# A change to a kernel

A Trainium2 kernel in Tile. Each change is traced through the code before it is run; then its result is given, and at the end why.

## The inputs

From the reference program:

~~~python
D_MODEL = 1024
BATCH = 1
SEQ = 1024
DEPTH = 1
CHUNK = 64
CONV_WIDTH = 512
CONV_GROUPS = 8
CONV_TAPS = 3
N_HEADS = 8
HEAD_DIM = 64
ATTN_WIDTH = N_HEADS * HEAD_DIM
D_FF = 4 * D_MODEL
Q_BLOCK = 128
N_MOD = 6
EPS = 1e-6
IN_COLS = 3 * CONV_WIDTH + 3 * ATTN_WIDTH + 2 * D_MODEL
kernel_name = "hybrid_shortconv_stickbreaking_block"
_drawn_inputs = setup_inputs
def setup_inputs(seed: int = 0) -> dict:
    key = jax.random.key(seed)
    ks = jax.random.split(key, 16)
    f32 = jnp.float32
    L, D = DEPTH, D_MODEL
    def nrm(k, shape, fan_in):
        return jax.random.normal(k, shape, f32) * (fan_in ** -0.5)
    def gain(k):
        return 1.0 + 0.05 * jax.random.normal(k, (L, D), f32)
    return {
        "x": jax.random.normal(ks[0], (BATCH, SEQ, D), f32),
        "c": jax.random.normal(ks[1], (BATCH, D), f32),
        "w_ada": nrm(ks[2], (L, D, N_MOD * D), D) * 0.5,
        "b_ada": 0.01 * jax.random.normal(ks[3], (L, N_MOD * D), f32),
        "g_pre_mix": gain(ks[4]),
        "g_post_mix": gain(ks[5]),
        "g_pre_mlp": gain(ks[6]),
        "g_post_mlp": gain(ks[7]),
        "w_in": nrm(ks[8], (L, D, IN_COLS), D),
        "conv_w": nrm(ks[9], (L, CONV_TAPS, CONV_WIDTH), CONV_TAPS),
        "w_proj_conv": nrm(ks[10], (L, CONV_WIDTH, D), CONV_WIDTH),
        "w_proj_attn": nrm(ks[11], (L, ATTN_WIDTH, D), ATTN_WIDTH),
        "w_out": nrm(ks[12], (L, D, D), D),
        "w_mlp_in": nrm(ks[13], (L, D, D_FF), D),
        "w_mlp_out": nrm(ks[14], (L, D_FF, D), D_FF),
    }
def setup_inputs(seed=0):
    import zlib
    import numpy as np
    out = dict(_drawn_inputs(seed))
    spreads = {}
    factors = {'b_ada': 3.55, 'g_post_mlp': 2.777}
    for name, (base, spread) in spreads.items():
        noise = np.random.default_rng([zlib.crc32(name.encode()), seed]).standard_normal(out[name].shape)
        drawn = base * np.exp(spread * noise) if base else spread * noise
        out[name] = __import__('jax').numpy.asarray(drawn.astype(out[name].dtype))
    for name, factor in factors.items():
        out[name] = (out[name] * factor).astype(out[name].dtype)
    return out
~~~

## The kernel

This version passes the check below. Parts that the changes do not touch are left out, as marked.

~~~python
from contextlib import ExitStack
import concourse.bass as bass
import concourse.tile as tile
from concourse import mybir
from concourse._compat import with_exitstack
from concourse.masks import make_identity
F32 = mybir.dt.float32
F32R = mybir.dt.float32r
BF16 = mybir.dt.bfloat16
AF = mybir.ActivationFunctionType
ALU = mybir.AluOpType
PSUM = bass.MemoryType.PSUM
DRAM = bass.MemoryType.DRAM
P = 128
D = 1024
T = 1024
NB = T // P
KC = D // P
CW = 512
NH = 8
HD = 64
DFF = 4096
EPS = 1e-6
HALF = 512
@with_exitstack
def block_kernel(
# ... lines 27 to 29 left out
    c: bass.AP,
    w_ada: bass.AP,
    b_ada: bass.AP,
    g_pre_mix: bass.AP,
    g_post_mix: bass.AP,
    g_pre_mlp: bass.AP,
    g_post_mlp: bass.AP,
    w_in: bass.AP,
    conv_w: bass.AP,
    w_proj_conv: bass.AP,
# ... lines 40 to 44 left out
):
    nc = tc.nc
    x, out = x[0], out[0]
    w_ada, w_in, conv_w = w_ada[0], w_in[0], conv_w[0]
    w_proj_conv, w_proj_attn, w_out = w_proj_conv[0], w_proj_attn[0], w_out[0]
    w_mlp_in, w_mlp_out = w_mlp_in[0], w_mlp_out[0]
    halves = (slice(0, HALF), slice(HALF, T))
    uid = [0]
    def nm(s):
        uid[0] += 1
        return f"{s}_{uid[0]}"
    def open_pool(es, name, **kw):
        kw = {"bufs": 1, "reuse_waits": "tile", **kw}
        return es.enter_context(tc.tile_pool(name=name, **kw))
    cst = ctx.enter_context(tc.tile_pool(name="cst", bufs=1))
    wp = ctx.enter_context(tc.tile_pool(name="wp", bufs=2))
    dram = ctx.enter_context(tc.tile_pool(name="dram", bufs=1, space=DRAM))
    y_d = dram.tile([4, P, T], F32, name="y_d")
    o_d = dram.tile([4, P, T], F32, name="o_d")
    sg_d = dram.tile([2 * KC, P, T], F32, name="sg_d")
    x1_d = dram.tile([T, D], F32, name="x1_d")
    f_d = dram.tile([DFF // P, P, T], F32, name="f_d")
    mod_d = dram.tile([4, D], F32, name="mod_d")
    def bank(pool, tag, bufs=None):
        return pool.tile([P, HALF], F32, tag=tag, name=nm(tag), bufs=bufs)
    def raw_tile(shape=(P, D), tag="raw"):
        return wp.tile(list(shape), F32, tag=tag, name=nm(tag), bufs=3 if tag == "raw" else 2)
    def f(ap):
        return ap.bitcast(F32)
    def sub(o, a, b, eng):
        eng.tensor_tensor(o, a, b, op=ALU.subtract)
    def add(o, a, b, eng):
        eng.tensor_tensor(o, a, b, op=ALU.add)
    def split(src, hi, lo, eng=nc.vector):
        nc.scalar.copy(hi, src)
        sub(lo, src, f(hi), eng)
    def load_cols(w, m):
        raw = raw_tile((P, KC, P))
        nc.sync.dma_start(raw, w[:, m * P : (m + 1) * P].rearrange("(a p) n -> p a n", p=P))
        hi = wp.tile([P, KC, P], F32R, tag="wh", name=nm("wh"), bufs=2)
        lo = wp.tile([P, KC, P], F32R, tag="wl", name=nm("wl"), bufs=2)
        split(raw, hi, lo)
        return hi, lo
    def mm3(ps, pairs):
        n = len(pairs)
        for i, ((lh, ll), (rh, rl)) in enumerate(pairs):
            nc.tensor.matmul(ps, lh, rh, start=i == 0, stop=False)
            nc.tensor.matmul(ps, lh, rl, start=False, stop=False)
            nc.tensor.matmul(ps, ll, rh, start=False, stop=i == n - 1)
    def rstd_of(parts):
        r = cst.tile([P, 1], F32, tag="rstd", name=nm("rstd"), bufs=4)
        v = cst.tile([P, 1], F32, tag="var", name=nm("var"), bufs=4)
        nc.vector.scalar_tensor_tensor(
            v, parts[:, 0:1], EPS, parts[:, 1:2], op0=ALU.add, op1=ALU.add
        )
        nc.gpsimd.tensor_tensor(r, v, mhalf, op=ALU.pow)
        return r
    def sums():
        return cst.tile([P, 2], F32, tag="ss", name=nm("ss"), bufs=6)
    def gemv(acc, j, new):
        nc.gpsimd.memset(acc, 0.0)
        nc.sync.dma_start(acc[0:1, :], b_ada[:, j * D : (j + 1) * D])
        for k in range(KC):
            raw = new(k)
            nc.sync.dma_start(raw, w_ada[k * P : (k + 1) * P, j * D : (j + 1) * D])
            nc.vector.scalar_tensor_tensor(
                acc, raw, c_col[:, k : k + 1], acc, op0=ALU.mult, op1=ALU.add
            )
            yield
    def columns(acc, dst, pool, tag):
        for q in range(2):
            ps = bank(pool, tag)
            for j in range(4):
                k = q * 4 + j
                nc.tensor.transpose(ps[:, j * P : (j + 1) * P], acc[:, k * P : (k + 1) * P], ident)
            nc.vector.tensor_reduce(
                dst[:, q * 4 : q * 4 + 4], ps.rearrange("p (a b) -> p a b", b=P),
                axis=mybir.AxisListType.X, op=ALU.add,
            )
    ORDER = (1, 2, 6, 5, 7, 3, 4)
    def side_s(x11, x12, x21, x22, new, eng):
        s1, s2, s3, s4 = (new() for _ in range(4))
        add(s1, x21, x22, eng)
        sub(s2, s1, x11, eng)
        sub(s3, x11, x21, eng)
        sub(s4, x12, s2, eng)
        return {1: x11, 2: x12, 3: s4, 4: x22, 5: s1, 6: s2, 7: s3}
    def side_t(y11, y12, y21, y22, new, eng):
        t1, t2, t3, t4 = (new() for _ in range(4))
        sub(t1, y12, y11, eng)
        sub(t2, y22, t1, eng)
        sub(t3, y22, y12, eng)
        sub(t4, y21, t2, eng)
        return {1: y11, 2: y21, 3: y22, 4: t4, 5: t1, 6: t2, 7: t3}
    def parts(src, new, eng):
        hi, lo = new(), new()
        split(src, hi, lo, eng)
        return hi, lo
    def build_t(quads, yop, i, k, eng=nc.vector):
        (q11, q12), (q21, q22) = quads[k]
        src = {1: q11, 2: q21, 3: q22, 4: q21, 5: q11, 6: q22, 7: q12}[i]
        if i == 6:
            sub(q11, q12, q11, eng)
            sub(q12, q22, q12, nc.gpsimd)
            sub(q22, q22, q11, eng)
        elif i == 4:
            sub(q21, q21, q22, nc.gpsimd)
        split(src, *yop[i][k])
    def pair_factors(raw, new_f, new_r):
        xs = {1: raw[0][:, :, :P], 2: raw[1][:, :, :P]}
        def split_of(i):
            if i not in xs:
                xs.update(side_s(
                    raw[0][:, :, :P], raw[1][:, :, :P], raw[0][:, :, P:], raw[1][:, :, P:],
                    new_f, nc.gpsimd,
                ))
            return parts(xs[i], lambda: new_r(i), nc.vector)
        return split_of
    def pair_products(pool, nk, xop, yop, keep, done):
        def product(i, ps, first):
            (xh, xl), yk = xop[i], yop[i]
            for k in range(nk):
                yh, yl = yk[k]
                for j, (l, r) in enumerate(
                    ((xh[:, k, :], yh), (xh[:, k, :], yl), (xl[:, k, :], yh))
                ):
                    nc.tensor.matmul(
                        ps, l, r, start=first and k == 0 and j == 0,
                        stop=k == nk - 1 and j == 2, skip_group_check=True,
                    )
        a, b = bank(pool, "s"), bank(pool, "s")
        product(1, a, True)
        c1 = keep(a, 0, 0)
        yield 1
        product(2, b, True)
        done(0, 0, b, c1)
        yield 2
        product(6, a, False)
        c2 = keep(a, 0, 1)
        yield 6
        cc = bank(pool, "s")
        product(5, cc, True)
        yield 5
        product(7, a, False)
        c3 = keep(a, 1, 1)
        done(1, 1, cc, c3)
        yield 7
        product(3, cc, False)
        done(0, 1, cc, c2)
        yield 3
        product(4, a, False)
        done(1, 0, a, None)
        yield 4
    def pipeline(n, factors, products, first=None, tail=None, early=None):
        split_of, xop, gens, late = {}, {p: {} for p in range(n)}, {}, []
        if first:
            done, split_of[0] = first
            xop[0].update(done)
        else:
            split_of[0] = factors(0)
        rest = [i for i in ORDER if i not in xop[0]]
        if not early:
            for i in rest:
                xop[0][i] = split_of[0](i)
# ... lines 209 to 213 left out
        for at, p in enumerate(order):
# ... lines 215 to 217 left out
            if early and at == 4:
                early()
            if p not in gens:
                gens[p] = products(p, xop[p])
            late.insert(len(late) if early and at == 3 else 0, (p, next(gens[p])))
            while late and not (early and at in (2, 3)):
                q, i = late.pop(0)
                if q + 1 < n:
                    if q + 1 not in split_of:
                        split_of[q + 1] = factors(q + 1)
                    xop[q + 1][i] = split_of[q + 1](i)
                elif tail:
                    tail(i)
        for g in gens.values():
            assert next(g, None) is None
    def out_pair():
        return [raw_tile((P, 2, HALF), t) for t in ("wh", "wl")]
    def flat(t):
        return t.rearrange("p a b -> p (a b)")
    def keeper(fo):
        def keep(ps, r, half):
            nc.scalar.copy(fo[r][:, half, :], ps)
            return fo[r][:, half, :]
        return keep
    def resident(m):
        where = {1: (0, 0), 2: (4, 0), 3: (4, 1), 5: (0, 1)}
        return {
            i: [tuple(t[:, k0 + k, halves[h]] for t in m) for k in range(4)]
            for i, (k0, h) in where.items()
        }
    def column_pair(w, c0):
        raws = []
        for kk in range(2):
            r = raw_tile((P, 4, 2 * P))
            nc.sync.dma_start(
                r, w[kk * HALF : (kk + 1) * HALF, c0 : c0 + 2 * P].rearrange("(a p) n -> p a n", p=P)
            )
            raws.append(r)
        return raws
    c_col = cst.tile([P, KC], F32, name="c_col")
    cw = cst.tile([P, 4, 3], F32, name="cw")
    a1 = cst.tile([P, KC], F32, name="a1")
    b1 = cst.tile([P, KC], F32, name="b1")
    a2 = cst.tile([P, KC], F32, name="a2")
    b2 = cst.tile([P, KC], F32, name="b2")
    gcol = cst.tile([P, 2, KC], F32, name="gcol")
    with nc.allow_non_contiguous_dma(reason="small vectors"):
        nc.sync.dma_start(c_col, c.rearrange("o (k p) -> p (o k)", p=P))
        nc.sync.dma_start(gcol[:, 0, :], g_pre_mix.rearrange("o (k p) -> p (o k)", p=P))
    ident = cst.tile([P, P], F32, name="ident")
    make_identity(nc, ident)
    ones = cst.tile([P, P], F32, name="ones")
    nc.gpsimd.memset(ones, 1.0)
    mhalf = cst.tile([P, 1], F32, name="mhalf")
    nc.gpsimd.memset(mhalf, -0.5)
    dmask = cst.tile([P, T], BF16, name="dmask")
    nc.gpsimd.memset(dmask[:, : T - P], 0.0)
    nc.gpsimd.memset(dmask[:, T - P :], 1.0)
    nc.gpsimd.affine_select(
        dmask[:, T - P :], dmask[:, T - P :], pattern=[[1, P]], compare_op=ALU.is_ge,
        fill=0.0, base=0, channel_multiplier=-1,
    )
    conv_es, big, attn = ExitStack(), ExitStack(), ExitStack()
    cv = open_pool(conv_es, "cv", side="right")
    hp = open_pool(big, "hp")
    hT = (hp.tile([P, KC, T], F32R, name="hTh"), hp.tile([P, KC, T], F32R, name="hTl"))
    vp = open_pool(attn, "vp")
    vs = vp.tile([P, NB, NH, 2, HD], F32R, name="vs")
    with ExitStack() as es:
        st = open_pool(es, "st")
        pst = open_pool(es, "pst", space=PSUM)
        v0 = 3 * CW + 2 * NH * HD
        SW = 2 * P
        xs, wv, vb, turned = {}, {}, {}, {}
        begun, opened = set(), []
        bcol = cst.tile([P, 2, KC], F32, name="bcol")
        with nc.allow_non_contiguous_dma(reason="small vectors"):
            nc.sync.dma_start(bcol, b_ada[:, : 2 * D].rearrange("o (j k p) -> p (o j) k", p=P, j=2))
        accs = [cv.tile([P, D], F32, tag=t, name=nm("acc"), bufs=1) for t in ("acc", "cy")]
        mod = bank(pst, "c", 1)
        def x_block(b):
            tag = ("wl", "wh", "wl", "wh", "cu", "row", "raw", "raw")[b]
            if 4 <= b < 6:
                xt = cv.tile([P, T + 2 * (b == 4)], F32, tag=tag, name=nm("xb"), bufs=1)[:, :D]
            else:
                xt = raw_tile(tag=tag)
            nc.sync.dma_start(xt, x[b * P : (b + 1) * P, :])
            ss = sums()
            for q in range(2):
                junk = st.tile([P, HALF], F32, tag="tmp", name=nm("junk"), bufs=4)
                nc.scalar.activation(
                    junk, xt[:, halves[q]], AF.Square, scale=D**-0.5, accum_out=ss[:, q : q + 1]
                )
            nc.vector.tensor_scalar(xt, xt, rstd_of(ss), None, op0=ALU.mult)
            xs[b] = xt
        def column(s, j, n):
            c0 = 4 * s + 2 * j + n
            return mod[:, c0 : c0 + 1]
        def slab(s, j, half):
            cols, on_pe = slice(s * SW, (s + 1) * SW), (s, j, half) in ON_PE
            raw = (
                st.tile([P, 4, SW], F32, tag="wa", name=nm("wa"), bufs=3) if half
                else raw_tile((P, 4, SW))
            )
            nc.sync.dma_start(
                raw,
                w_ada[halves[half], j * D + s * SW : j * D + (s + 1) * SW].rearrange(
                    "(a p) n -> p a n", p=P
                ),
            )
            for a in range(4):
                ck = c_col[:, half * 4 + a : half * 4 + a + 1]
                if on_pe:
                    for n in range(2):
                        accumulate(column(s, j, n), raw[:, a, n * P : (n + 1) * P], ck)
                elif (s, j) not in begun:
                    nc.vector.tensor_scalar(accs[j][:, cols], raw[:, a, :], ck, None, op0=ALU.mult)
                    begun.add((s, j))
                else:
                    nc.vector.scalar_tensor_tensor(
                        accs[j][:, cols], raw[:, a, :], ck, accs[j][:, cols], op0=ALU.mult, op1=ALU.add
                    )
        def accumulate(o, l, r):
            nc.tensor.matmul(o, l, r, start=not opened, stop=True, skip_group_check=True)
            opened.append(o)
        def gains(s):
            for j in range(2):
                for n in range(2):
                    k = 2 * s + n
                    if (s, j) in begun:
                        accumulate(column(s, j, n), accs[j][:, k * P : (k + 1) * P], ones[:, 0:1])
            ks = slice(2 * s, 2 * s + 2)
            add(a1[:, ks], mod[:, 4 * s + 2 : 4 * s + 4], bcol[:, 1, ks], nc.vector)
            add(b1[:, ks], mod[:, 4 * s : 4 * s + 2], bcol[:, 0, ks], nc.vector)
            nc.vector.scalar_tensor_tensor(
                a1[:, ks], a1[:, ks], 1.0, gcol[:, 0, ks], op0=ALU.add, op1=ALU.mult
            )
        def value_rows(s):
            raw = raw_tile((P, 2, CW))
            nc.sync.dma_start(
                raw, w_in[s * SW : (s + 1) * SW, v0 : v0 + CW].rearrange("(a p) n -> p a n", p=P)
            )
            for n in range(2):
                hi, lo = wv[2 * s + n] = tuple(
                    st.tile([P, CW], F32R, name=f"wv{w}{2 * s + n}") for w in "hl"
                )
                split(raw[:, n, :], hi, lo, nc.gpsimd)
        def turn(k, blocks):
            pt = turned[k, blocks] = bank(pst, "tr", 2)
            for i, b in enumerate(blocks):
                nc.tensor.transpose(pt[:, i * P : (i + 1) * P], xs[b][:, k * P : (k + 1) * P], ident)
        def shift(k, blocks):
            n, pt = len(blocks) * P, turned.pop((k, blocks))
            t = st.tile([P, HALF], F32, tag="tmp", name=nm("tmp"), bufs=4)
            nc.scalar.activation(
                t[:, :n], pt[:, :n], AF.Identity, scale=a1[:, k : k + 1], bias=b1[:, k : k + 1]
            )
            to = slice(blocks[0] * P, blocks[0] * P + n)
            split(t[:, :n], hT[0][:, k, to], hT[1][:, k, to])
        def values(k, blocks):
            for b in blocks:
                if not k:
                    vb[b] = bank(pst, "v", 5)
                s = slice(b * P, (b + 1) * P)
                (lh, ll), (rh, rl) = (hT[0][:, k, s], hT[1][:, k, s]), wv[k]
                for i, (l, r) in enumerate(((lh, rh), (lh, rl), (ll, rh))):
                    nc.tensor.matmul(
                        vb[b], l, r, start=k == 0 and i == 0, stop=k == KC - 1 and i == 2,
                        skip_group_check=True,
                    )
                if k == KC - 1:
                    split(
                        vb[b].rearrange("p (h d) -> p h d", d=HD),
                        vs[:, b, :, 0, :], vs[:, b, :, 1, :],
                    )
        ON_PE = {(0, 0, 0), (0, 0, 1)}
        groups = {"A": (0, 1, 2, 3), "B": (4,), "C": (5, 6, 7), "a": (0, 1), "d": (2, 3), "b": (4,), "c": (5, 6, 7)}
        steps = {"x": x_block, "s": slab, "g": gains, "w": value_rows}
        def run(order):
            for step in order.split():
                what, n = step.rstrip("0123456789"), [int(d) for d in step if d.isdigit()]
                if what in steps:
                    steps[what](*n)
                else:
                    {"t": turn, "h": shift, "v": values}[what[0]](*n, groups[what[1]])
        order = """
            x0 x1 s000 x2 x3 tA0 tA1 s001 s010 s011 g0 w0 hA0 hA1 va0 vd0 x4 s100 s101 s110 s111 w1 tB0 tB1 hB0 hB1 va1 g1 vd1 tA2 tA3 hA2 hA3 vb0 vb1
            va2 vd2 tB2 tB3 hB2 hB3 va3 s200 s201 s210 s211 g2 w2 vd3 tA4 tA5 hA4 hA5 vb2 vb3
            va4 vd4 tB4 tB5 hB4 hB5 va5 s300 s301 s310 s311 g3 w3 vd5 tA6 tA7 hA6 hA7 vb4 vb5
            x5 x6 x7 va6 vd6 tB6 tB7 hB6 hB7 va7 vd7 tC0 tC1 hC0 hC1 vb6 vb7
            vc0 tC2 hC2 vc1 tC3 hC3 vc2 tC4 hC4 vc3 tC5 hC5 vc4 tC6 hC6 vc5 tC7 hC7 vc6 vc7
        """
        with tc.manual_schedule(engines={mybir.EngineType.PE, mybir.EngineType.SP}):
            run(order)
    psm_es = ExitStack()
    psm = open_pool(psm_es, "psm", bufs=3, space=PSUM)
    with nc.allow_non_contiguous_dma(reason="small vectors"):
        for k in range(4):
            nc.sync.dma_start(
                cw[:, k, :], conv_w[:, k * P : (k + 1) * P].rearrange("t p -> p t")
            )
        nc.sync.dma_start(gcol[:, 1, :], g_pre_mlp.rearrange("o (k p) -> p (o k)", p=P))
    def project(ps, w, half):
        s = halves[half]
        for k in range(KC):
            for i, (a, b) in enumerate(((0, 0), (0, 1), (1, 0))):
                nc.tensor.matmul(
                    ps, w[a][:, k, :], hT[b][:, k, s], start=k == 0 and i == 0,
                    stop=k == KC - 1 and i == 2, skip_group_check=True,
                )
            yield k
    with ExitStack() as es:
        at = open_pool(es, "at")
        pat = open_pool(es, "pat", space=PSUM)
        q0, k0 = 3 * CW, 3 * CW + NH * HD
        r = [slice(0, HD), slice(HD, P)]
        qkl = {}
        def queries(p):
            qs = [at.tile([P, T], F32R, tag="qs", name=nm("qs"), bufs=3) for _ in range(2)]
            qkl[p] = [qs]
            def use(half, ps):
                s = halves[half]
                for e in range(2):
                    nc.scalar.activation(qs[e][r[e], s], ps[r[e]], AF.Copy, scale=HD**-0.5)
                    nc.vector.scalar_tensor_tensor(
                        qs[e][r[1 - e], s], ps[r[e]], HD**-0.5, f(qs[e][r[e], s]),
                        op0=ALU.mult, op1=ALU.subtract,
                    )
            return use
        def keys(p):
            ks = [at.tile([P, T], F32R, tag="ks", name=nm("ks"), bufs=3) for _ in range(2)]
            kl = at.tile([P, T], F32R, tag="kl", name=nm("kl"), bufs=2)
            qkl[p] += [ks, kl]
            def use(half, ps):
                s = halves[half]
                for e in range(2):
                    nc.scalar.copy(ks[e][r[e], s], ps[r[e]])
                    nc.scalar.copy(ks[e][r[1 - e], s], ps[r[e]])
                    nc.vector.tensor_tensor(
                        kl[r[e], s], ps[r[e]], f(ks[e][r[e], s]), op=ALU.subtract
                    )
            return use
        uy = {}
        def conv_gate(k):
            uy[k] = y = cv.tile([P, T], F32, tag="cy", name=nm("cy"), bufs=1)
            return lambda half, ps: nc.scalar.copy(y[:, halves[half]], ps)
        def conv_taps(k):
            u = cv.tile([P, T + 2], F32, tag="cu", name=nm("cu"), bufs=1)
            y = uy[k]
            nc.gpsimd.memset(u[:, 0:2], 0.0)
            def use(half, ps):
                s = halves[half]
                nc.vector.tensor_tensor(
                    u[:, s.start + 2 : s.stop + 2], ps, y[:, s], op=ALU.mult
                )
                nc.vector.tensor_scalar(
                    y[:, s], u[:, s.start : s.stop], cw[:, k, 0:1], None, op0=ALU.mult
                )
                for j in (1, 2):
                    nc.vector.scalar_tensor_tensor(
                        y[:, s], u[:, s.start + j : s.stop + j], cw[:, k, j : j + 1], y[:, s],
                        op0=ALU.mult, op1=ALU.add,
                    )
            return use
        def conv_out(k):
            y = uy[k]
            def use(half, ps):
                s = halves[half]
                nc.vector.tensor_tensor(y[:, s], ps, y[:, s], op=ALU.mult)
                nc.sync.dma_start(y_d[k, :, s], y[:, s])
            return use
        def projections(seq):
            ahead = load_cols(w_in, seq[0][1])
            for n, (begin, m, j) in enumerate(seq):
                w = ahead
                if n + 1 < len(seq):
                    ahead = load_cols(w_in, seq[n + 1][1])
                use = begin(j)
                for half in range(2):
                    ps = bank(psm, "mm")
                    for k in project(ps, w, half):
                        if k == KC - 1:
                            use(half, ps)
                        yield
        conv = [
            (fn, m0 + k, k) for k in range(4)
            for fn, m0 in ((conv_gate, CW // P), (conv_taps, 2 * CW // P), (conv_out, 0))
        ]
        qk = [(fn, m0 // P + p, p) for p in range(4) for fn, m0 in ((queries, q0), (keys, k0))]
        CONV = ((2, 0, 0), (1, 0, 0), (1, 0, 1), (1, 2, 1))
        seq, rest = qk[0:2], list(conv)
        for p, (n0, n1, n2) in enumerate(CONV):
            seq += rest[:n0] + qk[2 * p + 2 : 2 * p + 4] + rest[n0 : n0 + n1 + n2]
            rest = rest[n0 + n1 + n2 :]
        fill = projections(seq + rest)
        def weights_of(hd, i, out):
            p, e = hd // 2, hd % 2
            qs, ks, kl = qkl[p]
            rows = slice(e * HD, (e + 1) * HD)
            w = (i + 1) * P
            t = slice(i * P, (i + 1) * P)
            pt = at.tile([P, T + 1], F32, tag="pt", name=nm("pt"), bufs=2)
            if i % 2:
                a = cv.tile([P, T], F32, tag=("acc", "row")[i // 2 % 2], name=nm("a"), bufs=1)
            else:
                a = at.tile([P, T], F32, tag="a", name=nm("a"), bufs=2)
            out.append(a)
            nc.gpsimd.memset(pt[:, w : w + 1], 1.0)
            for s0 in range(0, w, HALF):
                s1 = min(w, s0 + HALF)
                m1 = max(s1, s0 + 2 * P)
                z = bank(pat, "z", 2)
                nc.tensor.matmul(
                    z[:, : m1 - s0], qs[e][:, t], ks[e][:, s0:m1], start=True, stop=False
                )
                nc.tensor.matmul(
                    z[:, : m1 - s0], qs[e][rows, t], kl[rows, s0:m1], start=False, stop=True
                )
                nc.scalar.activation(pt[:, s0:s1], z[:, : s1 - s0], AF.Sigmoid, scale=-1.0)
                nc.scalar.activation(a[:, s0:s1], z[:, : s1 - s0], AF.Sigmoid)
                if s1 == w:
                    nc.gpsimd.affine_select(
                        a[:, i * P : w], a[:, i * P : w], pattern=[[-1, P]],
                        compare_op=ALU.is_gt, fill=0.0, base=0, channel_multiplier=1,
                    )
                    nc.vector.tensor_tensor_scan(
                        pt[:, 0:w][:, ::-1], pt[:, 0:w][:, ::-1], dmask[:, T - w : T][:, ::-1],
                        1.0, ALU.mult, ALU.max,
                    )
                    nc.vector.tensor_tensor(a[:, 0:w], a[:, 0:w], pt[:, 1 : w + 1], op=ALU.mult)
                yield
        def weights(hd, g, aa):
            for i in (2 * g, 2 * g + 1):
                yield from weights_of(hd, i, aa)
        def attend(hd, g, aa):
            p, e = hd // 2, hd % 2
            own, other = slice(e * HD, (e + 1) * HD), slice((1 - e) * HD, (2 - e) * HD)
            parts, po = {}, None
            def turn(jp):
                diag = jp == g
                pa = bank(pat, "tr", 2)
                th, tl = parts[jp] = turned[seen[0] % 2]
                seen[0] += 1
                pa3 = pa.rearrange("p (a b) -> p a b", b=P)
                for j in range(2):
                    for t in range(2):
                        if diag and j > t:
                            continue
                        s = (2 * jp + j) * P
                        nc.tensor.transpose(pa3[:, 2 * j + t, :], aa[t][:, s : s + P], ident)
                for b in ((slice(0, 2), slice(3, 4)) if diag else (slice(0, 4),)):
                    to = slice(b.start + 1, b.stop + 1)
                    split(pa3[:, b, :], th[:, to, :], tl[:, to, :])
            def weigh(jp):
                nonlocal po
                po = po if jp else bank(pat, "o", 1)
                for j in range(2):
                    v = vs[:, 2 * jp + j, hd, :, :]
                    for n, part in enumerate(parts[jp]):
                        nc.tensor.matmul(
                            po[:, : 2 * P], v,
                            part[:, 0:5:4, :] if j and jp == g else part[:, 2 * j + 1 : 2 * j + 3, :],
                            start=jp == 0 and j == 0 and n == 0,
                            stop=jp == g and j == 1 and n == 1,
                        )
            def finish():
                ot = at.tile([P, 2 * P], F32, tag="ot", name=nm("ot"), bufs=1)
                nc.scalar.copy(ot[own], po[other, : 2 * P])
                nc.vector.tensor_tensor(ot[own], po[own, : 2 * P], ot[own], op=ALU.add)
                nc.sync.dma_start(o_d[p, own, 2 * g * P : (2 * g + 2) * P], ot[own])
            for jp in range(g + 1):
# ... lines 589 to 595 left out
        PACE = (1, 1, 1, 1)
        def window(u):
            now = attend(*units[u], aa[u])
            aa[u + 1] = []
            nxt = weights(*units[u + 1], aa[u + 1]) if u + 1 < len(units) else iter(())
            going = [nxt, now]
            while going:
                for it in list(going):
                    if next(it, "end") == "end":
                        going.remove(it)
                    else:
                        yield
        turned = [[at.tile([P, 5, P], F32R, name=nm("tu")) for _ in "hl"] for _ in range(2)]
# ... lines 609 to 614 left out
        with tc.manual_schedule(engines={mybir.EngineType.PE}):
            for _ in range(5 * KC):
                next(fill)
            for _ in weights(0, 0, aa[0]):
                pass
            for p, (n0, n1, n2) in enumerate(CONV):
                mid = n1 + 2 * (p < 3)
                for us, n in ((range(0, 3), n0), (range(3, 7), mid), (range(7, 8), n2)):
                    steps = sum(
                        PACE[u % 4] * (2 * (u % 4) + 2 + (2, 4, 4, 2)[u % 4] * (8 * p + u + 1 < len(units)))
                        for u in us
                    )
                    credit = 0.0
                    for u in us:
                        for _ in window(8 * p + u):
                            credit += PACE[u % 4] * KC * (2 * n - (not (p or us[0]))) / steps
                            while credit >= 1.0 - 1e-6:
                                credit -= 1.0
                                next(fill)
            due.pop()()
    attn.close()
    ga0 = 3 * CW + 3 * NH * HD
    psg_es = ExitStack()
    with ExitStack() as es:
# ... lines 639 to 641 left out
        for i in (4, 6, 7):
            t = [gy.tile([P, 4, HALF], F32R, name=f"gy{i}{w}") for w in "hl"]
            yop[i] = [tuple(u[:, k, :] for u in t) for k in range(4)]
        quads = []
        for k in range(4):
            e = {}
            for q, i in ((11, 1), (12, 5), (22, 3), (21, 2)):
                e[q] = gt.tile([P, HALF], F32, tag="e", name=nm("e"), bufs=8)
                hi, lo = yop[i][k]
                add(e[q], f(hi), f(lo), nc.gpsimd if q in (11, 21) else nc.vector)
            quads.append([[e[11], e[12]], [e[21], e[22]]])
            for i in (6, 7, 4):
# ... lines 654 to 660 left out
        def gate_factors(p):
            split_of = pair_factors(
                column_pair(w_in, ga0 + 2 * p * P),
                lambda: gt.tile([P, 4, P], F32, tag="s", name=nm("s"), bufs=4),
                lambda i: gt.tile([P, 4, P], F32R, tag="e", name=nm("t"), bufs=8)
                if p >= 2 and i in (7, 3, 4)
                else gt.tile([P, 4, P], F32R, tag="t", name=nm("t"), bufs=12),
            )
            def with_modulation(i):
                parts = split_of(i)
                if p >= 2:
                    next(mods, None)
                return parts
            return with_modulation
        def gate_products(p, xop):
            fo = out_pair()
            def done(r, half, ps, kept):
                o = fo[r][:, half, :]
                if kept is not None:
                    nc.vector.tensor_tensor(o, ps, kept, op=ALU.add)
                nc.scalar.activation(o, ps if kept is None else o, AF.Sigmoid)
                if (r, half) in ((0, 1), (1, 0)):
                    nc.sync.dma_start(sg_d[2 * p + r], flat(fo[r]))
            if p == KC - 1:
                for _ in mods:
                    pass
                load_y()
            return pair_products(psg, 4, xop, yop, keeper(fo), done)
        def modulation():
            ends = []
            def end(i, acc):
                if i in (1, 2):
                    columns(acc, b2 if i == 1 else a2, psg, "s")
                    return
                row = cv.tile([1, D], F32, tag="row", name=nm("row"), bufs=1)
                for q in range(2):
                    ps = bank(psg, "s")
                    nc.tensor.matmul(ps, ones, acc[:, halves[q]], start=True, stop=True)
                    nc.scalar.copy(row[:, halves[q]], ps[0:1, :])
                nc.sync.dma_start(mod_d[i : i + 1, :], row)
            for i in range(4):
                acc = cv.tile([P, D], F32, tag="acc", name=nm("acc"), bufs=1)
                for k in gemv(acc, 2 + i, lambda k: cv.tile(
                    [P, T + 2 * (k % 2)], F32, tag=("cy", "cu")[k % 2], name=nm("wa"), bufs=1
                )[:, :D]):
                    yield
                yield
                end(i, acc)
        mods = modulation()
        yq = []
        def load_y():
            for k, tag in zip(range(4), ("cu", "cy", "acc", "row")):
                t = cv.tile([P, T], F32, tag=tag, name=nm("yr"), bufs=1)
                nc.sync.dma_start(t, y_d[k])
                yq.append(t)
        pipeline(KC, gate_factors, gate_products)
    big.close()
    nc.vector.scalar_tensor_tensor(a2, a2, 1.0, gcol[:, 1, :], op0=ALU.add, op1=ALU.mult)
    gp_es, br_es, cy_es = ExitStack(), ExitStack(), ExitStack()
    gp = open_pool(gp_es, "gp", bufs=16)
    ow = open_pool(br_es, "ow")
    cyp = open_pool(cy_es, "cyp", side="right")
    def gslot(dtype=F32, shape=(P, HALF)):
        return gp.tile(list(shape), dtype, tag="g", name=nm("g"))
    def branch_operand(pool, raw):
        parts_of = []
        for k in range(4):
            hi, lo = (pool.tile([P, T], F32R, name=nm("br")) for _ in "hl")
            split(raw[k], hi, lo)
            parts_of.append([(hi[:, h], lo[:, h]) for h in halves])
        return parts_of
    def branch_weight(w, p):
        raw = raw_tile((P, 4, 2 * P))
        nc.sync.dma_start(
            raw, w[:, 2 * p * P : (2 * p + 2) * P].rearrange("(a p) n -> p a n", p=P)
        )
        hi, lo = raw_tile((P, 4, 2 * P), "wh"), raw_tile((P, 4, 2 * P), "wl")
        hi, lo = hi.bitcast(F32R), lo.bitcast(F32R)
        split(raw, hi, lo)
        return hi, lo
    def branch(w, operand, m0, use):
        ahead = branch_weight(w, 0)
        for p in range(KC // 2):
            hi, lo = ahead
            if p + 1 < KC // 2:
                ahead = branch_weight(w, p + 1)
            for m in (2 * p, 2 * p + 1):
                sg = ow.tile([P, T], F32, tag="sg", name=nm("sg"), bufs=4)
                nc.sync.dma_start(sg, sg_d[m0 + m])
                s = slice((m % 2) * P, (m % 2 + 1) * P)
                for half in range(2):
                    ps = bank(psg, "s")
                    mm3(ps, [((hi[:, k, s], lo[:, k, s]), operand[k][half]) for k in range(4)])
                    use(m, half, ps, sg[:, halves[half]])
    yop = branch_operand(cyp, yq)
    oq = []
    for k, tag in zip(range(4), ("cu", "cy", "acc", "row")):
        t = cv.tile([P, T], F32, tag=tag, name=nm("or"), bufs=1)
        nc.sync.dma_start(t, o_d[k])
        oq.append(t)
    g1 = {}
    def gated(m, half, ps, sg):
        t = g1[m, half] = gslot()
        nc.vector.tensor_tensor(t, ps, sg, op=ALU.mult)
    branch(w_proj_conv, yop, 0, gated)
    oop = branch_operand(ow, oq)
# ... lines 767 to 770 left out
    mT = (mp.tile([P, KC, T], F32R, name="mTh"), mp.tile([P, KC, T], F32R, name="mTl"))
    rows = {}
    def row_parts(k, new):
        raw = raw_tile()
        nc.sync.dma_start(raw, w_out[k * P : (k + 1) * P, :])
        rows[k] = [(new(), new()) for _ in range(2)]
        for q in range(2):
            nc.scalar.copy(rows[k][q][0], raw[:, halves[q]])
        for q in range(2):
            hi, lo = rows[k][q]
            sub(lo, raw[:, halves[q]], f(hi), nc.vector)
    def merged(m, half, ps, sg):
        o, t = ow.tile([P, HALF], F32, tag="o", name=nm("o"), bufs=4), g1[m, half]
        nc.vector.tensor_tensor(o, ps, sg, op=ALU.mult)
        add(t, t, o, nc.gpsimd)
        late.append((m, half))
        if len(late) > 1:
            merge()
    def merge():
        m, half = late.pop(0)
        split(g1[m, half], mT[0][:, m, halves[half]], mT[1][:, m, halves[half]])
        if half and m >= 5:
            row_parts(m - 5, lambda: gslot(F32R))
# ... lines 794 to 799 left out
    def hslot(dtype=F32, shape=(P, HALF)):
        return tk.tile(list(shape), dtype, tag="h", name=nm("h"), bufs=16)
    def yslot(dtype=F32R, shape=(P, HALF)):
        return tk.tile(list(shape), dtype, tag="y", name=nm("y"), bufs=24)
    mlp_first = {}
    def mlp_factors(p):
        raw = column_pair(w_mlp_in, 2 * p * P)
        def new(i):
            ahead = i in (1, 2)
            at = gslot if p == 1 and ahead or p % 2 == 0 else hslot
            at = yslot if p == 0 and ahead else at
            return at(F32R, (P, 4, P))
        return pair_factors(raw, lambda: gslot(F32, (P, 4, P)), new)
# ... lines 813 to 829 left out
            t = raw_tile(tag="wh")
# ... lines 831 to 879 left out
    NP = DFF // (2 * P)
    GROUPS = (2, 4, 4, 4, 2)
    NG = len(GROUPS)
    HERE = {
# ... lines 884 to 886 left out
    WHERE = {
# ... lines 888 to 890 left out
    SUMS = {
# ... lines 892 to 899 left out
    def raw_of(role, j, side):
        if (role, j, side) not in raw_at:
            if role == "X":
                for q in range(2):
                    t = raw_tile((P, 2, HALF), "wh" if side == "x" else "wl")
                    for r in range(2):
                        raw_at["X", 2 * q + r, side] = t[:, r, :]
            else:
                raw_at[role, j, side] = gslot() if j < 2 else hslot()
        return raw_at[role, j, side]
    def load(g, role, sides="xy"):
        p0 = sum(GROUPS[:g])
        for j in range(GROUPS[g]):
            for side in sides:
                a, n = HERE[side][role]
                m = 2 * (p0 + j) + a
                src = f_d[m] if side == "y" else w_mlp_out[m * P : (m + 1) * P, :]
                nc.sync.dma_start(raw_of(role, j, side), src[:, halves[n]])
# ... lines 918 to 949 left out
        at = n % 2, j, side
        if at not in made_at:
# ... lines 952 to 955 left out
        def rest_of_h():
            norm_columns(prev, NB - 1)
            for i in (6, 7, 4):
                yop[i] = [(yslot(), yslot()) for _ in range(4)]
            for i in (3, 6, 5, 7, 4):
                for k in range(4):
                    build_t(quads, yop, i, k)
        def mlp_products(p, xop):
            fo = out_pair()
            def done(r, half, ps, kept):
                o = fo[r][:, half, :]
                if kept is None:
                    nc.scalar.copy(o, ps)
                else:
                    nc.vector.tensor_tensor(o, ps, kept, op=ALU.add)
                nc.vector.scalar_tensor_tensor(o, o, 0.0, o, op0=ALU.max, op1=ALU.mult)
                if (r, half) in ((0, 1), (1, 0)):
                    nc.sync.dma_start(f_d[2 * p + r], flat(fo[r]))
            return pair_products(psg, 4, xop, yop, keeper(fo), done)
        def mlp_tail(i):
            if i == 1:
                for role in "ADBC":
                    load(0, role)
            elif i == 5:
                make(0)
            elif i == 3:
                make(1)
# ... lines 983 to 987 left out
    with ExitStack() as es:
        ml = open_pool(es, "ml", side="right")
        fr = open_pool(es, "fr", bufs=16, side="right")
        acc = ml.tile([P, NB, D], F32, name="ffacc")
        def frslot():
            return fr.tile([P, HALF], F32R, tag="fr", name=nm("fr"))
        STEPS = (
# ... lines 995 to 998 left out
        def product(ps, fs, b, start):
            s = slice(b * P, (b + 1) * P)
            for j, ((xh, xl), (yh, yl)) in enumerate(fs):
                for n, (l, r) in enumerate(((yh, xh), (yh, xl), (yl, xh))):
                    nc.tensor.matmul(
                        ps, l[:, s], r, start=start and j == 0 and n == 0,
                        stop=j == len(fs) - 1 and n == 2, skip_group_check=True,
                    )
        def gather(ps, b, half, n, fresh):
            o = acc[:, half * 4 + b, halves[n]]
            if fresh:
                nc.scalar.copy(o, ps)
            else:
                nc.vector.tensor_tensor(o, ps, o, op=ALU.add)
# ... lines 1013 to 1035 left out
        def finish_half(b, q, eng):
            n, s = halves[q], slice(b * P, (b + 1) * P)
            if b not in blocks:
                xt = [fr.tile([P, HALF], F32, tag="fr", name=nm("xt")) for _ in "01"]
# ... lines 1040 to 1057 left out
        WHOLE = {2: (0, 0), 7: (1, 1), 3: (1, 0), 4: (0, 1)}
# ... lines 1059 to 1071 left out
_INS = ["x", "c", "w_ada", "b_ada", "g_pre_mix", "g_post_mix", "g_pre_mlp", "g_post_mlp",
        "w_in", "conv_w", "w_proj_conv", "w_proj_attn", "w_out", "w_mlp_in", "w_mlp_out"]
_OUTS = [((1, 1024, 1024), "float32")]
def kernel(**inputs):
# ... lines 1076 to 1082 left out
    for name in _INS:
        a = _np.ascontiguousarray(inputs[name])
        arrays[f"in_{name}_dram"] = a
        args.append(nc.dram_tensor(f"in_{name}_dram", a.shape, _mybir.dt.from_np(a.dtype), kind="ExternalInput").ap())
    for i, (shape, dtype) in enumerate(_OUTS):
        dt = _mybir.dt.from_np(_np.dtype(dtype))
        args.append(nc.dram_tensor(f"out_{i}_dram", shape, dt, kind="ExternalOutput").ap())
# ... lines 1090 to 1095 left out
~~~

## The check

Each version is built for the chip and then run in the instruction-level simulator with its race detector on. The run must end, and the outputs must be finite and agree with the reference within bounds. A version can fail by a data race, a semaphore race, a deadlock, NaN or inf, wrong values, a read of memory that it has not written, or a refusal by the build. The simulator fills memory that was never written with NaN and refuses most reads of bytes that still belong to an earlier tile. Tile gives a tile its slot at its first write; tiles of one tag take their slots in the order in which the code first writes them, while other ready work may be reordered; a deadlock over slots is found when the kernel is built. The race detector takes semaphore waits and drains, with what follows from them, as order. Queue order serves between TensorE's matmuls and transposes, except in the row-tile case below; on another engine it does not order a compute instruction's write after an earlier compute instruction's read, whatever the distance. It also counts as data races, when nothing orders them, two engines on one PSUM bank and 32-partition quadrant, reads included; two matmuls from different row tiles of one tiling mode into one bank and quadrant; and two Pool instructions in which different Q7 cores both read or both write the same 16 partitions, the cores being counted from each operand's start partition. A wait on an engine's compute instruction covers its earlier compute instructions. Most reads of SBUF or PSUM bytes last written under another tensor's name are refused, padding included.

## Change 1, to the kernel above

~~~diff
--- before.py
+++ after.py
@@ -287,9 +287,8 @@
         st = open_pool(es, "st")
         pst = open_pool(es, "pst", space=PSUM)
         v0 = 3 * CW + 2 * NH * HD
-        SW = 2 * P
         xs, wv, vb, turned = {}, {}, {}, {}
-        begun, opened = set(), []
+        opened, staged = [], [0]
         bcol = cst.tile([P, 2, KC], F32, name="bcol")
         with nc.allow_non_contiguous_dma(reason="small vectors"):
             nc.sync.dma_start(bcol, b_ada[:, : 2 * D].rearrange("o (j k p) -> p (o j) k", p=P, j=2))
@@ -308,60 +307,63 @@
                 nc.scalar.activation(
                     junk, xt[:, halves[q]], AF.Square, scale=D**-0.5, accum_out=ss[:, q : q + 1]
                 )
-            nc.vector.tensor_scalar(xt, xt, rstd_of(ss), None, op0=ALU.mult)
+            nc.scalar.activation(xt, xt, AF.Copy, scale=rstd_of(ss))
             xs[b] = xt
-        def column(s, j, n):
-            c0 = 4 * s + 2 * j + n
-            return mod[:, c0 : c0 + 1]
-        def slab(s, j, half):
-            cols, on_pe = slice(s * SW, (s + 1) * SW), (s, j, half) in ON_PE
-            raw = (
-                st.tile([P, 4, SW], F32, tag="wa", name=nm("wa"), bufs=3) if half
-                else raw_tile((P, 4, SW))
-            )
-            nc.sync.dma_start(
-                raw,
-                w_ada[halves[half], j * D + s * SW : j * D + (s + 1) * SW].rearrange(
-                    "(a p) n -> p a n", p=P
-                ),
-            )
-            for a in range(4):
-                ck = c_col[:, half * 4 + a : half * 4 + a + 1]
-                if on_pe:
-                    for n in range(2):
-                        accumulate(column(s, j, n), raw[:, a, n * P : (n + 1) * P], ck)
-                elif (s, j) not in begun:
-                    nc.vector.tensor_scalar(accs[j][:, cols], raw[:, a, :], ck, None, op0=ALU.mult)
-                    begun.add((s, j))
-                else:
-                    nc.vector.scalar_tensor_tensor(
-                        accs[j][:, cols], raw[:, a, :], ck, accs[j][:, cols], op0=ALU.mult, op1=ALU.add
-                    )
+        def stage(shape):
+            staged[0] += 1
+            if staged[0] % 2:
+                return raw_tile(shape)
+            return st.tile(list(shape), F32, tag="wa", name=nm("wa"), bufs=3)
+        def column(k, j):
+            return mod[:, 2 * k + j : 2 * k + j + 1]
         def accumulate(o, l, r):
             nc.tensor.matmul(o, l, r, start=not opened, stop=True, skip_group_check=True)
             opened.append(o)
-        def gains(s):
+        def slab(k, n, j):
+            cols, rows, acc = slice(k * P, (k + n) * P), KC // n, accs[j]
+            on_pe, begun = ON_PE.get((k, j), ()), False
+            for q in range(n):
+                raw = stage((P, rows, n * P))
+                nc.sync.dma_start(
+                    raw,
+                    w_ada[q * rows * P : (q + 1) * rows * P, j * D + cols.start : j * D + cols.stop]
+                    .rearrange("(a p) n -> p a n", p=P),
+                )
+                for a in range(rows):
+                    m = q * rows + a
+                    cm = c_col[:, m : m + 1]
+                    if m in on_pe:
+                        for i in range(n):
+                            accumulate(column(k + i, j), raw[:, a, i * P : (i + 1) * P], cm)
+                    elif not begun:
+                        nc.vector.tensor_scalar(acc[:, cols], raw[:, a, :], cm, None, op0=ALU.mult)
+                        begun = True
+                    else:
+                        nc.vector.scalar_tensor_tensor(
+                            acc[:, cols], raw[:, a, :], cm, acc[:, cols], op0=ALU.mult, op1=ALU.add
+                        )
+        def gains(k, n):
             for j in range(2):
-                for n in range(2):
-                    k = 2 * s + n
-                    if (s, j) in begun:
-                        accumulate(column(s, j, n), accs[j][:, k * P : (k + 1) * P], ones[:, 0:1])
-            ks = slice(2 * s, 2 * s + 2)
-            add(a1[:, ks], mod[:, 4 * s + 2 : 4 * s + 4], bcol[:, 1, ks], nc.vector)
-            add(b1[:, ks], mod[:, 4 * s : 4 * s + 2], bcol[:, 0, ks], nc.vector)
+                for m in range(k, k + n):
+                    if len(ON_PE.get((k, j), ())) < KC:
+                        accumulate(column(m, j), accs[j][:, m * P : (m + 1) * P], ones[:, 0:1])
+            ks = slice(k, k + n)
+            m3 = mod[:, 2 * k : 2 * (k + n)].rearrange("p (k j) -> p j k", j=2)
+            add(a1[:, ks], m3[:, 1], bcol[:, 1, ks], nc.vector)
+            add(b1[:, ks], m3[:, 0], bcol[:, 0, ks], nc.vector)
             nc.vector.scalar_tensor_tensor(
                 a1[:, ks], a1[:, ks], 1.0, gcol[:, 0, ks], op0=ALU.add, op1=ALU.mult
             )
-        def value_rows(s):
-            raw = raw_tile((P, 2, CW))
+        def value_rows(k, n):
+            raw = stage((P, n, CW))
             nc.sync.dma_start(
-                raw, w_in[s * SW : (s + 1) * SW, v0 : v0 + CW].rearrange("(a p) n -> p a n", p=P)
+                raw, w_in[k * P : (k + n) * P, v0 : v0 + CW].rearrange("(a p) n -> p a n", p=P)
             )
-            for n in range(2):
-                hi, lo = wv[2 * s + n] = tuple(
-                    st.tile([P, CW], F32R, name=f"wv{w}{2 * s + n}") for w in "hl"
+            for i in range(n):
+                hi, lo = wv[k + i] = tuple(
+                    st.tile([P, CW], F32R, name=f"wv{w}{k + i}") for w in "hl"
                 )
-                split(raw[:, n, :], hi, lo, nc.gpsimd)
+                split(raw[:, i, :], hi, lo, nc.gpsimd)
         def turn(k, blocks):
             pt = turned[k, blocks] = bank(pst, "tr", 2)
             for i, b in enumerate(blocks):
@@ -390,7 +392,7 @@
                         vb[b].rearrange("p (h d) -> p h d", d=HD),
                         vs[:, b, :, 0, :], vs[:, b, :, 1, :],
                     )
-        ON_PE = {(0, 0, 0), (0, 0, 1)}
+        ON_PE = {(0, 0): range(8)}
         groups = {"A": (0, 1, 2, 3), "B": (4,), "C": (5, 6, 7), "a": (0, 1), "d": (2, 3), "b": (4,), "c": (5, 6, 7)}
         steps = {"x": x_block, "s": slab, "g": gains, "w": value_rows}
         def run(order):
@@ -401,9 +403,10 @@
                 else:
                     {"t": turn, "h": shift, "v": values}[what[0]](*n, groups[what[1]])
         order = """
-            x0 x1 s000 x2 x3 tA0 tA1 s001 s010 s011 g0 w0 hA0 hA1 va0 vd0 x4 s100 s101 s110 s111 w1 tB0 tB1 hB0 hB1 va1 g1 vd1 tA2 tA3 hA2 hA3 vb0 vb1
-            va2 vd2 tB2 tB3 hB2 hB3 va3 s200 s201 s210 s211 g2 w2 vd3 tA4 tA5 hA4 hA5 vb2 vb3
-            va4 vd4 tB4 tB5 hB4 hB5 va5 s300 s301 s310 s311 g3 w3 vd5 tA6 tA7 hA6 hA7 vb4 vb5
+            x0 x1 x2 x3 s010 s011 w01 tA0 tA1 g01 hA0 va0 s110 s111 w11 vd0 g11 hA1 va1 x4
+            s220 s221 w22 vd1 tB0 tB1 hB0 hB1 tA2 tA3 vb0 g22 hA2 hA3 vb1
+            va2 vd2 tB2 tB3 hB2 hB3 va3 s420 s421 g42 w42 vd3 tA4 tA5 hA4 hA5 vb2 vb3
+            va4 vd4 tB4 tB5 hB4 hB5 va5 s620 s621 g62 w62 vd5 tA6 tA7 hA6 hA7 vb4 vb5
             x5 x6 x7 va6 vd6 tB6 tB7 hB6 hB7 va7 vd7 tC0 tC1 hC0 hC1 vb6 vb7
             vc0 tC2 hC2 vc1 tC3 hC3 vc2 tC4 hC4 vc3 tC5 hC5 vc4 tC6 hC6 vc5 tC7 hC7 vc6 vc7
         """
~~~

### Trace

1. The diff, hunk by hunk.
 - `SW` and `begun` as an outer set go; `opened, staged = [], [0]` arrive.
 - `x_block`: the row scaling moves from `nc.vector.tensor_scalar` to `nc.scalar.activation(xt, xt, AF.Copy, scale=rstd_of(ss))`, in place.
 - `stage` alternates tag "raw" (pool wp, 3 slots) and tag "wa" (pool st, 3 slots).
 - `column(k, j)` renumbers the PSUM bank `mod` to column 2k+j.
 - `slab(k, n, j)` covers n column chunks over all 1024 rows; `gains(k, n)` and `value_rows(k, n)` take the same units.
 - `ON_PE` becomes a dict; `order` is rewritten for the manually scheduled PE and SP.

2. Parsing. `step.rstrip("0123456789")` turns `s010` into slab(0,1,0), `s221` into slab(2,2,1), `g42` into gains(4,2), `w62` into value_rows(6,2). The slabs cover chunks 0, 1, 2–3, 4–5, 6–7 for j=0 and j=1. The gains and the value rows cover the same chunks once each. No printed use of `SW` remains.

3. Slab indices. For n=1: rows=8, one trip q=0, tile (P,8,128), w_ada rows 0:1024, m=0..7. For n=2: rows=4, q=0 takes rows 0:512 with m=0..3, q=1 takes 512:1024 with m=4..7, tile (P,4,256). The source columns start at j*1024+k*128, so slab(6,2,1) reads 1792:2048, which is in bounds. `begun` starts False and turns True at m=0, so each accumulator slice is first overwritten and then receives seven additions. Both q trips share one call, so keeping `begun` local loses nothing.

4. Is the unwritten part of `accs[0]` read? `ON_PE.get((0, 0))` is range(8), so slab(0,1,0) sends all eight m to the PE and never writes `accs[0][:, 0:128]`. In gains(0,1), j=0 has `len(...) < KC`, 8 < 8, which is false and skips that matmul. j=1 gets the empty tuple and reads `accs[1][:, 0:128]`, written by s011. Chunk 1 has no entry and both its slices are written by s110 and s111. Every slice read has a writer.

5. Written-bits in `mod`. The first accumulate is column 0 at m=0 with `start=not opened`, true. Per the Trainium skill's PSUM page it clears the bits of the whole bank on the written quadrants, here all four. Trips m=1..7 add to column 0. Column 1 comes in g01 as one product with ones: its bit is clear, so it overwrites. Columns 2..15 each get one product. The last, gains(6,2), writes columns 12, 14, 13, 15. Nothing restarts the bank.

6. Readout. `m3 = mod[:, 2*k:2*(k+n)]` viewed as j, k with j=2. For k=6, n=2 the columns are 12..15; `m3[:, 1]` is 13 and 15 (scale), `m3[:, 0]` is 12 and 14 (shift). These meet `bcol[:, 1, 6:8]` and `bcol[:, 0, 6:8]` with shape [P,2]. For n=1 the shape is [P,1]. The element step of 2 is a free-dimension step, legal for VectorE, and only one tensor input is PSUM. The columns are right.

7. Could VectorE read `mod` while the PE writes another column? g01 reads 0 and 1; g11 then writes 2 and 3 in the same bank. Both are accesses to the one tile `mod`, and Tile serializes two engines on a bank within a tensor. The VectorE adds of g01 need nothing from g11, so the PE's wait is satisfiable.

8. The ScalarE scaling. The two Square passes read xt and accumulate into `ss[:, 0:1]` and `ss[:, 1:2]`. `rstd_of` reads both on VectorE into v, Pool forms r, and the Copy reads r. Is the in-place write ordered after the Square reads on the same engine? The chain ScalarE to VectorE to Pool to ScalarE consists of semaphore-ordered data dependencies and covers both reads. The Trainium skill gives ACTIVATE scale as an immediate or a [128,1] per-partition pointer; r is [P,1] F32 in SBUF. The value is xt times r in fp32, the same product as before. Whether the builder takes the whole tile `r` rather than a slice as `scale` has no printed precedent; `tensor_scalar` took that object before, and whole tiles serve as operands throughout.

9. Slots of "raw" and "wa". Staged numbers: 1 s010 raw, 2 s011 wa, 3 w01 raw, 4 s110 wa, 5 s111 raw, 6 w11 wa, 7–10 s220 and s221 alternating, 11 w22 raw, 12–15 s42x, 16 w42 wa, 17–20 s62x, 21 w62 raw. Number 7 needs one of numbers 1, 3 and 5 released, such as number 1 (PE products of s010, issued before any transpose). Number 8 needs one of the wa tiles before it released, such as s011 (VectorE only); number 9 a raw one, such as w01 (split on ScalarE and Pool); number 12 a wa one, such as w11 (split likewise). In the middle, number 16 (wa) needs one of the wa tiles still held released, such as number 10, part of s221, on VectorE only. x6 and x7 then take raw once two of 17, 19 and 21 are released, whose consumers need only their loads. No SP load waits on something issued behind it on SP.

10. Sizes. Slabs take 8*128*4 = 4096 B or 4*256*4 = 4096 B; value rows take 2048 B or 4096 B. Both tags already held 4096 B, so space does not grow. A smaller w01 or w11 writes `raw[:, 0, :]` entirely and reads exactly that.

11. PE order and the two "tr" banks. tA0 and tA1 fill both. tB0 needs hA0 or hA1, which need g01 and g11; tB1 needs one more release. The order has g01 hA0 … g11 hA1 before tB0 and tB1. tA2 and tA3 follow hB0 and hB1; hA2 and hA3 follow g22. Next, tB2 and tB3 follow hA2 and hA3. Moving tA2 and tA3 ahead of g22 holds both banks, but g22's products go into `mod` and need only accs. No cycle appears.

12. Values and their operands. va0 follows w01 and hA0; vd0 reads the same chunk. va1 and vd1 follow w11 and hA1. vb0 follows x4, tB0, hB0. va2 follows w22 and hA2; va4 follows w42 and hA4; va6 follows w62 and hA6. Each block sees k=0..7 once in increasing order, including vb6, vb7 and vc0..vc7. Five "v" banks hold blocks 0–4; vc0 comes after va7, vd7 and vb7. Every wv and hT slice is written before it is read.

13. x4's junk follows the t of hA0 and hA1 in code. Those need g01 and g11, not x4; x4's load follows w11 on SP. The 4-slot "rstd" tag lets x4 wait for one of the Copies of x0 to x3, which all precede it. No circular wait.

14. Remaining part: later phases use `a1`, `b1`, tags "acc" and "cy" exactly as released here. The left-out portions of pipeline, attend and the others do not decide any step above.

15. Weighing. Indices, PSUM bits, ordering and slots all close. The riskiest new access is the in-place ScalarE Copy, ordered by `rstd_of(ss)` reading both accumulated columns. A residual risk is the builder's handling of a tile as `scale` with Copy, or of the partial index `m3[:, 1]`. The forecast is that the version should pass.

Verdict before the run: it passes the check (chance of passing: 88 in 100).

### Result

The version passed the check.

## Why change 1 passed

A near version deadlocked:

~~~text
DeadlockException: Deadlock detected!
Tile cu_184_1131 (needed by I-1132, InstMemset from kernel.py::470) is waiting for a slot of tag 'cu' of pool 'cv' (bufs=1); all of that tag's slots are held by xb_49_315.
Tile tr_55_327 (needed by I-328, InstMatmult from kernel.py::370) is waiting for a slot of tag 'tr' of pool 'pst' (bufs=2); all of that tag's slots are held by tr_47_299, tr_48_304.
Tile raw_136_829 (needed by I-830, InstDMACopy from kernel.py::83) is waiting for a slot of tag 'raw' of pool 'wp' (bufs=3); all of that tag's slots are held by raw_100_587, raw_133_823, raw_94_575.
[cut]
~~~

From that version to this one:

~~~diff
--- before.py
+++ after.py
@@ -404,6 +404,6 @@
                     {"t": turn, "h": shift, "v": values}[what[0]](*n, groups[what[1]])
         order = """
-            x0 x1 x2 x3 s010 s011 w01 tA0 tA1 g01 hA0 va0 s110 s111 w11 vd0 g11 hA1 va1
-            s220 s221 w22 tA2 tA3 vd1 x4 tB0 tB1 hB0 hB1 vb0 g22 hA2 hA3 vb1
+            x0 x1 x2 x3 s010 s011 w01 tA0 tA1 g01 hA0 va0 s110 s111 w11 vd0 g11 hA1 va1 x4
+            s220 s221 w22 vd1 tB0 tB1 hB0 hB1 tA2 tA3 vb0 g22 hA2 hA3 vb1
             va2 vd2 tB2 tB3 hB2 hB3 va3 s420 s421 g42 w42 vd3 tA4 tA5 hA4 hA5 vb2 vb3
             va4 vd4 tB4 tB5 hB4 hB5 va5 s620 s621 g62 w62 vd5 tA6 tA7 hA6 hA7 vb4 vb5
~~~

The place most easily broken is the two-slot "tr" ring, `bank(pst, "tr", 2)`, because the new `order` turns two chunks before their gains are formed. A slot comes free only when `shift` reads it, and `hA2` and `hA3` need `a1` and `b1` from `g22`, whose accumulating matmuls run on the PE, whose order `tc.manual_schedule` fixes.

The near version issues `tA2 tA3 vd1 x4 tB0 tB1 hB0 hB1 vb0 g22 hA2 hA3`. `tA2` and `tA3` take both slots and `tB0` asks for a third. The releases wait for `g22`, whose matmuls stand behind `tB0` on the PE. The message fits: tr_55_327 waits while tr_47_299 and tr_48_304, by the order `tA2` and `tA3`, hold the tag. The "cu" wait likely follows from this: xb_49_315 is x4's tile, which the B transposes read. The "raw" wait is likely downstream too.

The passing line, `vd1 tB0 tB1 hB0 hB1 tA2 tA3 vb0 g22 hA2 hA3`, needs only `hA0` and `hA1` to free the slots for the B turns. No new turn stands between `tA3` and `g22`. The rule, slots and fixed order, comes from the code and the message.

On a chip. No chip run of this version is shown, and a pass in the simulator leaves that open.

The trace in hindsight. Step 11 decided it: it walked the two "tr" banks and found `g01`, `hA0`, `g11`, `hA1` ahead of `tB0` and `tB1`, and `g22` reachable while `tA2` and `tA3` hold both banks. One phrase there is false: "need only accs". The products of `g22` also read `ones[:, 0:1]` and stand behind `vb0` on the PE; neither closes a cycle. The staged numbers in step 9, the columns in steps 5 and 6 and the 4096 B in step 10 recount correctly. The result settles step 8's doubt about a whole tile as `scale` and step 15's about `m3[:, 1]`, for this build and simulator. Step 15 named the in-place Copy as the riskiest access; the near version failed on the "tr" ring. Step 3's "each accumulator slice" is false for slab(0, 1, 0), which, as step 4 says, writes no accumulator. Step 9's "need only their loads" leaves out `c_col`, which closes no cycle. Step 14 set the left-out parts aside without proof, and its claim that later phases use `a1` and `b1` has no support in the printed code, where only `gains` and `shift` use them.

To carry over. When a hand-ordered PE sequence is rearranged, count for each small PSUM ring which tiles are still unread at each new transpose, and check that no reader needed for a release depends on a matmul placed later on the PE.
